# A change to a kernel

A Trainium2 kernel in Tile. Each change is traced through the code before it is run; then its result is given, and at the end why.

## The inputs

From the reference program:

~~~python
D_MODEL = 1024
BATCH = 1
SEQ = 512
DEPTH = 2
SSM_GROUP = 16
N_GROUPS = D_MODEL // SSM_GROUP
SSM_STATE = 64
N_HEADS = 16
HEAD_DIM = D_MODEL // N_HEADS
ATTN_DIM = N_HEADS * HEAD_DIM
D_FF = 4 * D_MODEL
Q_BLOCK = 128
N_A_LAYERS = DEPTH // 2
N_B_LAYERS = DEPTH - N_A_LAYERS
RMS_EPS = 1e-6
DT_MIN = 1e-3
DT_MAX = 1e-1
DEPTH_2 = 1
MEM_LEN = 256
DIFF_HEADS = 8
DIFF_HEAD_DIM = 64
DIFF_V_DIM = 2 * DIFF_HEAD_DIM
DIFF_QK_WIDTH = DIFF_HEADS * 2 * DIFF_HEAD_DIM
DIFF_WIDTH = DIFF_HEADS * DIFF_V_DIM
CONV_WIDTH = D_MODEL
CONV_K = 3
MEM_HEADS = 4
MEM_HEAD_DIM = 256
MEM_WIDTH = MEM_HEADS * MEM_HEAD_DIM
N_BRANCH = 3
D_FF_2 = 4 * D_MODEL
NORM_EPS = 1e-6
MASK_VALUE = -1e30
SPLIT_SIZES = (DIFF_QK_WIDTH, DIFF_QK_WIDTH, DIFF_WIDTH, 3 * CONV_WIDTH, MEM_WIDTH, N_BRANCH * D_MODEL)
SPLIT_POINTS = tuple(int(v) for v in np.cumsum(SPLIT_SIZES)[:-1])
PROJ_WIDTH = int(sum(SPLIT_SIZES))
_drawn_inputs = setup_inputs
def setup_inputs(seed=0):
    out = dict(first_inputs(seed))
    for name, value in second_inputs(seed + 1).items():
        if name != "x":
            out[name + "_2"] = value
    return out
def setup_inputs(seed=0):
    import zlib
    import numpy as np
    out = dict(_drawn_inputs(seed))
    spreads = {}
    factors = {'ssm_a_re': 64.0,
     'norm_mem_g_2': 8.0,
     'q_norm_g_2': 6.577,
     'k_norm_g_2': 6.163,
     'lam_k1_2': 2.997,
     'lam_q2_2': 24.141,
     'lam_k2_2': 64.0,
     'subln_g_2': 11.855,
     'mq_norm_g_2': 8.0,
     'mk_norm_g_2': 8.0,
     'norm_mlp_g_2': 3.802}
    for name, (base, spread) in spreads.items():
        noise = np.random.default_rng([zlib.crc32(name.encode()), seed]).standard_normal(out[name].shape)
        drawn = base * np.exp(spread * noise) if base else spread * noise
        out[name] = __import__('jax').numpy.asarray(drawn.astype(out[name].dtype))
    for name, factor in factors.items():
        out[name] = (out[name] * factor).astype(out[name].dtype)
    return out
~~~

## The kernel

This version passes the check below. Parts that the changes do not touch are left out, as marked.

~~~python
import math
from contextlib import ExitStack
import numpy as np
import concourse.bass as bass
import concourse.tile as tile
from concourse import mybir
F32 = mybir.dt.float32
F32R = mybir.dt.float32r
I32 = mybir.dt.int32
AF = mybir.ActivationFunctionType
ALU = mybir.AluOpType
AX = mybir.AxisListType
P = 128
S = 512
D = 1024
M = 256
EPS = 1e-6
NEG = -1e30
MAGIC = 12582912.0
LAM_INIT = 0.8 - 0.6 * math.exp(-0.3 * 0)
AHEAD = 2
UBUFS = 10
SQ = (0, 1, 2, 3)
WH = (3, 5, 7)
WO = (4, 6, 8)
NT = (1, 2, 3, 5, 7)
NF = (1, 2, 5)
NM = (2, 3, 4)
PAIR = "pair"
FG = 2
EA = ("a11", "s1", "a12")
SW = ("woo",)
N0 = (-16, -11, -10, -9, -8, -7, -6, -6, -4, -4, -3, -1)
N1 = (-10, -7, -6, -5, -4, -4, -3, -3, -2, -2, -1, 0)
LEAD = (N0, N1)
WB = 16
ME = ("PE", "Activation")
TB = 75 - WB
WE = {"1": 1, "2": 0, "3": 1, "4": 1, "a11": 0, "s1": 0, "a12": 0, "s2": 0, "a22": 0, "s4": 0, "s3": 0}
PAIRED = (0, 4, 1, 5, 2, 6, 3, 7)
EM = 0
VX = (0, 0)
DF = (1,)
WL = (1, 1)
FILL = (9, 0, 2, 0, 1, 1, 0, 0, 2, 3, 0, 1, 1, 0, 1, 1, 0, 0, 0, 0, 2, 0, 1, 1, 0, 0, 0, 0, 0, 1, 0, 0, 2, 0, 1, 1, 0, 0, 1, 0, 0, 0, 0, 0, 6, 0, 2, 2, 0, 2, 6, 5, 1, 3)
MULT, ADD, SUB, MAX, MIN = ALU.mult, ALU.add, ALU.subtract, ALU.max, ALU.min
C_MSK, C_SH, C_SF, C_LT, C_HM, C_END = 0, 128, 176, 224, 230, 246
GAINS = ("mlp0", "mlp1", "kv", "mix1", "fin", "mix2", "mlp2", "mem")
G_OFF = {n: 8 * i for i, n in enumerate(GAINS)}
O_QN, O_KN, O_SUB, O_MQ, O_MK, O_BG, O_CW, O_BF, O_END = 64, 65, 66, 67, 69, 71, 95, 119, 120
def const_pack():
    c = np.zeros((P, C_END), np.float32)
    r = np.arange(P)
    c[:, C_MSK:C_MSK + 128] = np.where(r[None, :] > r[:, None], NEG, 0.0)
    for h in range(2):
        c[64 * h:64 * h + 64, C_SH + 16 + h] = 1.0
    c[:, C_SF + 16] = 1.0
    k = (r % 64) // 16
    c[:, C_LT + 0] = k == 2
    c[:, C_LT + 1] = k == 3
    c[:, C_LT + 2] = k < 2
    c[:, C_LT + 3] = -1.0 * (k == 0)
    c[:, C_LT + 4] = -1.0 * (k == 1)
    c[:, C_LT + 5] = k > 1
    for h in range(16):
        c[:, C_HM + h] = r % 16 == h
    return c
def bc_pack():
    b = np.zeros((64, 2, 8, 128), np.float32)
    for m in range(8):
        for o in (0, 32):
            b[o + 2 * m, 0, m, 0:64] = 1.0
            b[o + 2 * m + 1, 0, m, 64:128] = 1.0
            b[o + m, 1, m, :] = 1.0
    return b
def layout(**a):
    o = {}
    f = lambda k: np.asarray(a[k])
    c = np.ascontiguousarray
    o["cst"] = const_pack()
    o["idb"] = np.concatenate([np.eye(P), np.kron(np.eye(8), np.ones((16, 16)))], axis=1).astype(np.float32)
    o["bcs"] = bc_pack()
    x = f("x")[0]
    o["xT"] = c(x.T.reshape(8, P, S).transpose(1, 0, 2))
    o["xU"] = c(x.reshape(64, 8, 64, 16)[:, ::-1].transpose(1, 3, 2, 0).reshape(P, 64, 64))
    o["memT"] = c(f("mem_2")[0].T.reshape(8, P, M).transpose(1, 0, 2))
    def pair(v):
        return v.reshape((32, 2, 64) + v.shape[2:]).transpose(
            (1, 2, 0) + tuple(range(3, 1 + v.ndim))).reshape((P, 32) + v.shape[2:])
    pa = np.empty((P, 3, 32), np.float32)
    pa[:, 0] = pair(np.broadcast_to(f("ssm_log_dt")[0][:, None], (64, 64)))
    pa[:, 1] = pair(f("ssm_a_re")[0])
    pa[:, 2] = pair(f("ssm_a_im")[0])
    o["spA"] = pa
    o["spB"] = np.stack([pair(f("ssm_b_re")[0]), pair(f("ssm_b_im")[0])], axis=1)
    o["spC"] = np.stack([pair(f("ssm_c_re")[0].transpose(0, 2, 1)),
                         pair(f("ssm_c_im")[0].transpose(0, 2, 1))], axis=1)
    gd = np.zeros((P, 2, 64), np.float32)
    gd[:16, 0] = f("mix_norm")[0].reshape(64, 16).T
    gd[:16, 1] = f("ssm_d")[0].reshape(64, 16).T
    o["gd"] = gd
    gb = f("mix_norm")[0].reshape(32, 2, 16).transpose(1, 0, 2)
    o["gB"] = c(np.repeat(gb, 64, axis=0))
    col = lambda v: v.reshape(-1, P).T
    pc = np.zeros((P, O_END), np.float32)
    for n, v in zip(GAINS, (f("mlp_norm")[0], f("mlp_norm")[1], f("kv_norm"), f("mix_norm")[1], f("final_norm"),
                            f("norm_mix_g_2")[0], f("norm_mlp_g_2")[0], f("norm_mem_g_2")[0])):
        pc[:, G_OFF[n]:G_OFF[n] + 8] = col(v)
    pc[:, O_QN] = np.tile(f("q_norm_g_2")[0], 2)
    pc[:, O_KN] = np.tile(f("k_norm_g_2")[0], 2)
    pc[:, O_SUB] = f("subln_g_2")[0]
    pc[:, O_MQ:O_MQ + 2] = col(f("mq_norm_g_2")[0])
    pc[:, O_MK:O_MK + 2] = col(f("mk_norm_g_2")[0])
    pc[:, O_BG:O_BG + 24] = col(f("b_gate_2")[0])
    for i in range(3):
        pc[:, O_CW + 8 * i:O_CW + 8 * i + 8] = col(f("conv_w_2")[0][i])
    pc[:, O_BF] = np.tile(f("b_f"), 8)
# ... lines 118 to 120 left out
    def stat(w):
        kk, n = w.shape
        return c(w.reshape(kk // D, 8, P, n // P, P).transpose(3, 0, 2, 1, 4))
    def mov(w):
        return c(w.reshape(4, 2, P, 2, S).transpose(3, 0, 2, 1, 4))
    wg = f("ssm_w_glu")[0].reshape(4, 8, 2, 16, 2 * D).transpose(0, 2, 1, 3, 4).reshape(D, 2 * D)
    o["glu"] = stat(wg)
    for l in range(2):
        o[f"w1_{l}"] = stat(f("mlp_w1")[l])
        o[f"w2_{l}"] = stat(f("mlp_w2")[l])
    o["w1_2"] = stat(f("w_mlp_in_2")[0])
    o["w2_2"] = stat(f("w_mlp_out_2")[0])
# ... lines 133 to 135 left out
    o["wf"] = stat(np.tile(kvf[:, 2 * D:], (1, 8)))
# ... lines 137 to 149 left out
class Ctx:
    def __init__(self, nc, tc, a):
        self.nc, self.tc, self.a = nc, tc, a
        self.es, self.pe_ = ExitStack(), ExitStack()
        self.cp = self.pool(self.es, "cp", 1)
        self.wp = self.pool(self.es, "wp", 2)
        self.sm = self.pool(self.es, "sm", 2)
        self.zp = self.pool(self.es, "zp", 16)
        self.pm = self.pool(self.es, "pm", 2, space=bass.MemoryType.PSUM)
        self.tp = self.pa = None
        self.due = []
        self.rest = nc.vector
        self.n = 0
    def pool(self, es, n, b, **k):
        return es.enter_context(self.tc.tile_pool(name=n, bufs=b, **k))
    def close(self):
        self.pe_.close()
        self.es.close()
    def nm(self, s):
        self.n += 1
        return f"{s}_{self.n}"
    def t(self, s="t", dt=F32):
        return self.tp.tile([P, S], dt, tag="t", name=self.nm(s), bufs=TB - UBUFS)
    def u(self, s="u", dt=F32):
        return self.tp.tile([P, S], dt, tag="u", name=self.nm(s), bufs=UBUFS)
    def x(self, s, dt=F32R):
        return self.zp.tile([P, S], dt, tag="z", name=self.nm(s))
    def ps(self, s="ps"):
        return self.pa.tile([P, S], F32, tag="at", name=self.nm(s))
    def psum(self, bufs, banks=0):
        self.pe_.close()
        self.pa = self.pool(self.pe_, "pa", bufs, space=bass.MemoryType.PSUM, reuse_waits="tile")
        if banks:
            t = [self.pa.tile([P, S], F32, tag=f"bank{i}", name=self.nm("bank"), bufs=1) for i in range(5)]
            self.bank = [(t[2 * i], t[2 * i + 1], t[4][:, 256 * i:256 * i + 256]) for i in range(2)]
    def acc(self, s="acc"):
        return self.pm.tile([P, S], F32, tag="acc", name=self.nm(s))
    def macc(self, s="macc"):
        return self.pq.tile([P, S], F32, tag="mem", name=self.nm(s))
    def load_consts(self):
        nc = self.nc
        self.cst = self.cp.tile([P, C_END], F32, name="cst")
        d = self.cp.tile([P, 256], F32, name="idb")
        nc.sync.dma_start(d, self.a["idb"])
        self.ident, self.blk = d[:, 0:128], d[:, 128:256]
        self.ones = self.cp.tile([P, 128], F32, name="ones")
        nc.vector.memset(self.ones, 1.0)
        self.pc = self.cp.tile([P, O_END], F32, name="pcol")
        self.cr = self.cp.tile([P, 256 + C_LT - C_SH], F32R, name="cstr")
        self.ident_r, self.mask_r, self.sel = self.cr[:, 0:128], self.cr[:, 128:256], self.cr[:, 256:]
    def load_more(self):
        nc = self.nc
        nc.sync.dma_start(self.cst, self.a["cst"])
        nc.scalar.copy(self.ident_r, self.ident)
        nc.scalar.copy(self.mask_r, self.cst[:, C_MSK:C_MSK + 128])
        nc.scalar.copy(self.sel, self.cst[:, C_SH:C_LT])
    def gain(self, n):
        return self.pc[:, G_OFF[n]:G_OFF[n] + 8]
# ... lines 208 to 220 left out
    def rsqrt(self, out, ms, pool, shape):
        y = pool.tile(shape, F32, name=self.nm("rq_y"), tag=f"rq_y{shape[1]}")
        p = pool.tile(shape, F32, name=self.nm("rq_p"), tag=f"rq_p{shape[1]}")
        self.newton(out, ms, y, p)
    def exp(self, out, x, pool, shape):
        v = self.nc.vector
        w = shape[1]
        mk = lambda n, dt=F32: pool.tile(shape, dt, name=self.nm(n), tag=f"{n}{w}")
        k, r, acc, xc, sc = mk("ek"), mk("er"), mk("ea"), mk("ex"), mk("es", I32)
# ... lines 230 to 239 left out
    def hilo(self, src, hi, lo):
        self.nc.scalar.copy(hi, src)
        self.nc.vector.tensor_tensor(lo, src, hi.bitcast(F32), SUB)
    def raw(self, ap):
        w = self.wp.tile([P, 8, 128], F32, tag="wraw", name=self.nm("wraw"), bufs=4)
        self.nc.sync.dma_start(w.rearrange("p a b -> p (a b)"), ap.rearrange("p a b -> p (a b)"))
        return w
    def plan(self):
        o = [("glu", (m + d, 0), None) for m in range(8) for d in (8, 0)]
        two = lambda n, m0, c=0: o.extend((n, ((m, c), (m + 1, c)), PAIR) for m in range(m0, m0 + 8, 2))
        def mlp(n):
            for c in range(4):
                o.extend((f"w1_{n}", (8 * c + m, 0), None) for m in PAIRED)
                two(f"w2_{n}", 0, c)
        mlp(0)
        v = lambda n, half, g: o.extend((n, (half, kp), g) for kp in range(4))
# ... lines 256 to 283 left out
        self.order, self.used, self.now, self.ready, self.steps, self.at = o, 0, 0, {}, [], []
        t = 0
        for i, (name, idx, x) in enumerate(o):
            self.at.append(t)
            if x == PAIR:
                self.steps.extend((t + d, i, f) for d, f in zip(LEAD[o[i - 1][2] == PAIR], self.combine(i, name, idx)))
                t += 7
            else:
                d = 4 * AHEAD
                for b, y in ((1, 4), (2, 5)):
                    if i >= b and o[i - b][2] == PAIR and (b == 1 or o[i - 1][2] != PAIR):
                        d = y
                self.steps.append((t - d, i, lambda i=i, name=name, idx=idx, x=x: self.parts(i, name, idx, x)))
# ... lines 297 to 299 left out
    def parts(self, i, name, idx, gain):
        ap = self.a[name][idx]
        w = self.raw(ap)
        if gain is not None:
            sh = list(ap.shape)
            o = sh[1] * idx[1]
            f = w.rearrange("p a b -> p (a b)").rearrange("p (a b) -> p a b", a=sh[1])
            g = self.gain(gain)[:, o:o + sh[1]] if sh[1] < 8 else self.gain(gain)
            self.nc.gpsimd.tensor_tensor(f, f, g.unsqueeze(2).to_broadcast(sh), MULT)
        hl = [self.narrow(w[:, 4 * j:4 * j + 4], self.rest) for j in range(2)]
        self.ready[i] = tuple([x[j] for x in hl] for j in range(2))
    def narrow(self, w, e):
        hi, lo = (self.hp.tile([P, S], F32R, tag="w", name=self.nm(n), bufs=WB) for n in ("whi", "wlo"))
        x, y = (t.rearrange("p (a b) -> p a b", b=128) for t in (hi, lo))
        self.nc.scalar.copy(x, w)
        e.tensor_tensor(y, w, x.bitcast(F32), SUB)
        return hi, lo
    def combine(self, i, name, idx):
# ... lines 318 to 320 left out
        def load():
            for o in range(2):
                ap = self.a[name][idx[o]]
                if name[:2] == "w2":
                    for k in range(2):
                        q[o + 1, k + 1] = self.t("pw")
                        self.nc.sync.dma_start(q[o + 1, k + 1], ap[:, 4 * k:4 * k + 4].rearrange("p a b -> p (a b)"))
                else:
                    w = self.raw(ap).rearrange("p a b -> p (a b)")
                    q[o + 1, 1], q[o + 1, 2] = w[:, 0:S], w[:, S:2 * S]
        def parts(n, key):
            def do():
                hi, lo = r[n] = [self.hp.tile([P, S], F32R, tag="w", name=self.nm(n), bufs=WB) for n in ("whi", "wlo")]
                self.nc.scalar.copy(hi, q[key])
                W[n].tensor_tensor(lo, q[key], hi.bitcast(F32), SUB)
            return do
        def sub(n, out, x, y, op=SUB):
            def do():
                if out not in q:
                    q[out] = self.u("ws")
                W[n].tensor_tensor(q[out], q[x], q[y], op)
            return do
        W = {n: (v, g_)[x] for n, x in WE.items()}
# ... lines 344 to 346 left out
    def supply(self, t):
        self.now = max(self.now, t)
        while self.steps and self.steps[-1][0] <= self.now:
            self.steps.pop()[2]()
    def weights(self, key):
        assert self.order[self.used] == key, (self.order[self.used], key)
        self.supply(self.at[self.used])
        self.used += 1
        return self.ready.pop(self.used - 1) if key[2] != PAIR else self.ready[self.used - 1]
    def later(self, n, fn):
        self.due.append([n, fn])
    def tick(self):
        now = []
        for d in self.due:
            d[0] -= 1
            if d[0] <= 0:
                now.append(d)
        self.due = [d for d in self.due if d[0] > 0]
        for d in now:
            d[1]()
    def flush(self):
        while self.due:
            self.tick()
    def group(self, name, idx, xs, fold=None, p=None):
        p, run = self.begin(name, idx, xs, fold, p)
        run(0, 8 * len(idx))
        return p
    def begin(self, name, idx, xs, fold=None, p=None):
        pe = self.nc.tensor
        self.tick()
        p = self.acc() if p is None else p
        last = 8 * len(idx) - 1
        w = {}
        def run(k0, k1):
            for i in range(k0, k1):
                if i // 8 not in w:
                    w[i // 8] = self.weights((name, idx[i // 8], fold))
                hi, lo = w[i // 8]
                k = i % 8
                if k and k % 2 == 0:
                    self.supply(self.now + 1)
                xh, xl = xs[0][i], xs[1][i]
                c = slice(128 * (k % 4), 128 * (k % 4) + 128)
                wh, wl = hi[k // 4][:, c], lo[k // 4][:, c]
                pe.matmul(p, wh, xh, start=i == 0, stop=False)
                pe.matmul(p, wh, xl, start=False, stop=False)
                pe.matmul(p, wl, xh, start=False, stop=i == last)
        return p, run
    def tokens(self, name, xs, half, fold=None, each=None):
        pe = self.nc.tensor
        acc = [self.ps("acv") for _ in range(4)]
# ... lines 398 to 412 left out
    def pair(self, name, idx, B, h1, h2, add, early=False):
        self.tick()
        w = self.weights((name, idx, PAIR))
        L, H = slice(0, 256), slice(256, 512)
        X, Y, Z, V = self.ps("sx")[:, L], self.ps("sy")[:, L], self.ps("sz")[:, L], self.acc("sv")[:, L]
        o = {11: h1[:, L], 12: h1[:, H], 21: h2[:, L], 22: h2[:, H]}
        seen = set()
        prods = {"a11": (X, 11, True, (11,)), "s1": (Y, "t1", True, (22,)), "a12": (Z, 21, True, (11,)),
                 "s2": (X, "t2", False, (12,)), "a22": (V, "t4", True, (21,)), "s4": (Y, 22, False, (12,)),
                 "s3": (X, "t3", False, (21, 22))}
        seq = [(a, range(4)) for a in prods]
        if early:
            seq = [(a, range(3)) for a in EA] + [(a, (3,)) for a in EA] + [x for x in seq if x[0] not in EA]
        for a, ks in seq:
            p, b, start, into = prods[a]
            hi, lo = w[a]
            for k in ks:
                xh, xl = B[b, k]
                c = slice(128 * k, 128 * k + 128)
                for i, (l, r) in enumerate(((hi, xh), (hi, xl), (lo, xh))):
                    self.nc.tensor.matmul(p, l[:, c], r, start=start and k == i == 0, stop=k == 3 and i == 2,
                                          skip_group_check=True)
            if k < 3:
                continue
            for q in into:
                add(o[q], p, q not in seen)
                seen.add(q)
            if a != "s3":
                self.supply(self.now + 1)
    def fresh(self, o, p, first):
        if first:
            self.nc.scalar.copy(o, p)
        else:
            self.nc.vector.tensor_tensor(o, p, o, ADD)
    def pair_new(self, name, idx, B, n="pn", early=False):
        o = self.t(n), self.t(n)
        self.pair(name, idx, B, *o, self.fresh, early)
        return o
    def quarters(self, B, k, e1, e2, make, e=None):
        v = e or self.nc.vector
        L, H = slice(0, 256), slice(256, 512)
# ... lines 454 to 466 left out
        B[11, k] = x, y
# ... lines 468 to 470 left out
        acc = [self.u("ssum") for _ in sums]
# ... lines 472 to 475 left out
                self.hilo(h[m], a, b)
            else:
                s_.activation(a, h[m], AF.Copy, scale=g[:, m:m + 1])
                v.scalar_tensor_tensor(b, h[m], g[:, m:m + 1], a.bitcast(F32), MULT, SUB)
            hi.append(a)
            lo.append(b)
            for i, (f, e) in enumerate(sums):
                q = sq[(len(sums) * m + i) % 4] if m else acc[i]
                s_.activation(q, h[m], AF.Square, scale=1.0 if f is None else f[:, m:m + 1])
                if m:
                    e.tensor_tensor(acc[i], acc[i], q, ADD)
        return (hi, lo), acc
    def halves(self, x, e):
        hi, lo = self.t("sh", F32R), self.t("sl", F32R)
        self.nc.scalar.copy(hi, x)
        e.tensor_tensor(lo, x, hi.bitcast(F32), SUB)
        return hi, lo
    def colsum(self, acc):
        p = self.ps("csum")
        for t in range(4):
            for i, x in enumerate(acc):
                self.nc.tensor.matmul(p[:, 2 * t:2 * t + 2], x[:, 128 * t:128 * t + 128], self.ones_r[:, 0:2],
                                      start=i == 0, stop=i == 1)
        return p[:, 0:8].rearrange("p (t x) -> p t x", x=2)[:, :, 0]
    def allsum(self, acc):
        p = self.ps("rbp")
        for i, x in enumerate(acc):
            self.nc.tensor.matmul(p, self.ones_r, x, start=i == 0, stop=i == 1)
        return p
    def small(self, n, w=4):
        return self.sm.tile([P, w], F32, tag=f"{n}{w}", name=self.nm(n))
    def diag(self, col):
        v = self.nc.vector
        dg, r = [], self.sm.tile([P, 2, 4], F32R, name=self.nm("dgc"), tag="dgc")
        v.tensor_copy(r[:, 0], col)
        v.tensor_tensor(r[:, 1], col, r[:, 0].bitcast(F32), SUB)
        for i in range(2):
            dg.append(self.t("dg", F32R))
            v.tensor_tensor(dg[i].rearrange("p (t q) -> p t q", q=P), self.ident.unsqueeze(1).to_broadcast([P, 4, P]),
                            r[:, i].bitcast(F32).unsqueeze(2).to_broadcast([P, 4, P]), MULT)
        return dg
    def bcast(self, dg, name="rb"):
        p = self.allsum(dg)
        rb = self.t(name)
        self.nc.scalar.copy(rb, p)
        return rb
    def rcol(self, p):
        ms, rc = self.small("ms"), self.small("rc")
        self.nc.vector.tensor_scalar(ms, p, 1.0 / D, EPS, MULT, ADD)
        self.rsqrt(rc, ms, self.sm, [P, 4])
        return rc
    def glu(self, x, zs):
        v, s_ = self.nc.vector, self.nc.scalar
        for m in range(8):
            early = self.ps if m < 2 else self.acc
            pg = self.group("glu", [(8 + m, 0)], zs, p=early())
            th = self.t("th")
            s_.activation(th, pg, AF.Tanh, scale=0.5)
            pv = self.group("glu", [(m, 0)], zs, p=early())
            v.scalar_tensor_tensor(th, th, 1.0, pv, ADD, MULT)
            v.scalar_tensor_tensor(x[m], th, 0.5, x[m], MULT, ADD)
        return x
    def mlp(self, h, n, out=None):
        v, s_, g_, pe = self.nc.vector, self.nc.scalar, self.nc.gpsimd, self.nc.tensor
        xs, (sq,) = self.split(h, self.gain(f"mlp{n}"), ((None, EM and g_ or v),))
        R, F, B, wait = {}, {}, {}, []
        L, H = slice(0, 256), slice(256, 512)
        def n0():
            R["q"] = self.halves(sq, g_)
        def n1():
            R["d"] = self.diag(self.rcol(self.colsum(R["q"])))
        def n2():
            R["b"] = self.bcast(R["d"])
            while wait:
                hidden(*wait.pop(0))
        for i, f in zip(NM, (n0, n1, n2)):
            self.later(i, f)
        def cut(src, n, k, o):
            if (n, k) not in B:
                B[n, k] = self.t(n, F32R), self.t(n, F32R)
            a, b = (x[:, 256 * o:256 * o + 256] for x in B[n, k])
            s_.copy(a, src)
            v.tensor_tensor(b, src, a.bitcast(F32), SUB)
            return a, b
        def hidden(src, k, half):
            e = self.t("e")
            v.scalar_tensor_tensor(e, src, 0.0, R["b"], MAX, MULT)
            s_.activation(e, e, AF.Square)
            if not half:
                t = self.u("t1")
                F[k] = e, t
                B[11, k] = cut(e[:, L], "b1t", k, 0)
                v.tensor_tensor(t[:, L], e[:, H], e[:, L], SUB)
                B["t1", k] = cut(t[:, L], "b1t", k, 1)
                return
            e1, t = F.pop(k)
            x, y = self.t("b2", F32R), self.t("b2", F32R)
            self.hilo(e, x, y)
            B[21, k], B[22, k] = (x[:, L], y[:, L]), (x[:, H], y[:, H])
            z = self.u("t2")
            v.tensor_tensor(z[:, L], e[:, H], t[:, L], SUB)
            v.tensor_tensor(z[:, H], e[:, L], z[:, L], SUB)
            x, y = self.t("t24", F32R), self.t("t24", F32R)
            self.hilo(z, x, y)
            B["t2", k], B["t4", k] = (x[:, L], y[:, L]), (x[:, H], y[:, H])
            v.tensor_tensor(t[:, H], e1[:, H], e[:, H], SUB)
            B["t3", k] = cut(t[:, H], "t3t", k // 2, k % 2)
        add = lambda o, p, first: v.tensor_tensor(o, p, o, ADD)
        with self.tc.manual_schedule(engines={getattr(mybir.EngineType, e) for e in ME}):
            for c in range(4):
                B.clear()
                first = []
                if c == 0 and FG:
                    first = [self.begin(f"w1_{n}", [(m, 0)], xs) for m in PAIRED[:FG]]
                    for r in ((0, 6), (6, 8)):
                        for x in first:
                            x[1](*r)
                for m in PAIRED:
                    p = first.pop(0)[0] if first else self.group(f"w1_{n}", [(8 * c + m, 0)], xs)
                    if "b" in R:
                        hidden(p, m % 4, m // 4)
                    else:
                        u = self.t("u")
                        s_.copy(u, p)
                        wait.append((u, m % 4, m // 4))
                for m in range(0, 8, 2):
                    self.pair(f"w2_{n}", ((m, c), (m + 1, c)), B, h[m], h[m + 1], add)
                    if c == 3 and out is not None:
                        self.nc.sync.dma_start(out[:, m], h[m])
                        self.nc.sync.dma_start(out[:, m + 1], h[m + 1])
    def scores(self, pairs, s):
        pe = self.nc.tensor
        X, Y, Z = self.bank[s]
        out = [Y[:, 0:128], Z, Y[:, 128:512], X]
        for qb in (1, 3, 0, 2):
            L = 128 * (qb + 1)
            for i, (l, r) in enumerate(pairs):
                pe.matmul(out[qb], l[:, 128 * qb:128 * qb + 128], r[:, 0:L], start=i == 0, stop=False,
                          skip_group_check=True)
            pe.matmul(out[qb][:, L - 128:L], self.ident_r, self.mask_r, start=False, stop=True,
                      skip_group_check=True)
        return out
    def softmax(self, sc, scale=None):
        v, s_ = self.nc.vector, self.nc.scalar
        X, Y, Z = (self.t(n) for n in ("px", "py", "pz"))
        o = [Y[:, 0:128], Z[:, 0:256], Y[:, 128:512], X]
        nm, su, rs = self.small("nm"), self.small("su"), self.small("rs")
        nm2 = nm if scale is None else self.small("nm2")
        for qs in ((1,), (3, 0, 2)) if scale is not None else ((1,), (3,), (0,), (2,)):
            for qb in qs:
                v.tensor_reduce(nm[:, qb:qb + 1], sc[qb], AX.X, MAX, negate=True)
            if scale is not None:
                c = slice(1, 2) if len(qs) == 1 else slice(0, 4)
                v.tensor_tensor(nm2[:, c], nm[:, c], scale[:, c], MULT)
            for qb in qs:
                c = slice(qb, qb + 1)
                s_.activation(o[qb], sc[qb], AF.Exp, bias=nm2[:, c], scale=1.0 if scale is None else scale[:, c],
                              accum_out=su[:, c])
        v.reciprocal(rs, su)
        return o, rs
    def transposed(self, pr, s, z=None):
        pe = self.nc.tensor
        X, Y, Z = self.bank[s]
        Z = Z if z is None else z
        o = [X, Y[:, 0:384], Z, Y[:, 384:512]]
        for kb in (0, 1, 3, 2):
            for qb in range(kb, 4):
                pe.transpose(o[kb][:, 128 * (qb - kb):128 * (qb - kb) + 128],
                             pr[qb][:, 128 * kb:128 * kb + 128], self.ident)
        hl = []
        for p, w in ((X, 512), (Y, 512), (Z, 256)):
            a, b = (self.t(n, F32R)[:, :w] for n in ("ph", "pl"))
            self.hilo(p, a, b)
            hl.append((a, b))
        return [hl[0], tuple(x[:, 0:384] for x in hl[1]), hl[2], tuple(x[:, 384:512] for x in hl[1])]
    def pv(self, o, pt, vh, vl):
        pe = self.nc.tensor
        for kb in range(4):
            ah, al = pt[kb]
            d = o[:, 128 * kb:512]
            pe.matmul(d, vh[kb], ah, start=kb == 0, stop=False, skip_group_check=True)
            pe.matmul(d, vh[kb], al, start=False, stop=False, skip_group_check=True)
            pe.matmul(d, vl[kb], ah, start=False, stop=kb == 3, skip_group_check=True)
    def normed(self, h, rb, g=None):
        v, xs = self.nc.vector, ([], [])
        def each(kp):
            for m in (2 * kp, 2 * kp + 1):
                n = self.u("xn")
                if g is None:
                    v.tensor_tensor(n, h[m], rb(), MULT)
                else:
                    v.scalar_tensor_tensor(n, h[m], g[:, m:m + 1], rb(), MULT, MULT)
                make = self.x if kp < 3 else lambda s: self.t(s, F32R)
                x, y = make("nh"), make("nl")
                self.hilo(n, x, y)
                xs[0].append(x)
                xs[1].append(y)
        return xs, each
    def token_parts(self, acc, rc):
        v, s_ = self.nc.vector, self.nc.scalar
        vh, vl = [], []
        for t in range(4):
            a, b = self.t("vh", F32R), self.t("vl", F32R)
            s_.activation(a, acc[t], AF.Copy, scale=rc[:, t:t + 1])
            v.scalar_tensor_tensor(b, acc[t], rc[:, t:t + 1], a.bitcast(F32), MULT, SUB)
            vh.append(a)
            vl.append(b)
        return vh, vl
# ... lines 684 to 696 left out
    def pv2(self, o, pt, vs):
        pe = self.nc.tensor
        for kb in range(4):
            ah, al = pt[kb]
            c = slice(128 * kb, 512)
            pe.matmul(o[:, c], vs[kb], ah, start=kb == 0, stop=False, skip_group_check=True)
            pe.matmul(o[0:64, c], vs[kb][:, 0:64], al, start=False, stop=kb == 3, skip_group_check=True)
    def fox(self, h):
# ... lines 705 to 709 left out
        N = {}
        hd = self.dp.tile([8, P, S], F32, name="hd")
        def n0():
            N["q"] = self.halves(sq, v)
            for m in range(8):
                nc.sync.dma_start(hd[m], h[m])
        def n1():
            N["c"] = self.rcol(self.colsum(N["q"]))
            N["d"] = self.diag(N["c"])
        def n2():
            N["b"] = self.bcast(N["d"])
        for i, f in zip(NF, (n0, n1, n2)):
            self.later(i, f)
        acc = self.tokens("wv", xs, 0, "kv")
# ... lines 724 to 739 left out
        L, R = self.t("L"), self.t("R")
# ... lines 741 to 784 left out
        def outputs():
            for i in range(2):
                part.append(self.begin("wo", [(i, 0)], (oh, ol)))
            for i in range(2):
                for k in range(0, 6, 2):
                    part[i][1](k, k + 2)
                    yield
            for i in range(2):
                part[i][1](6, 7)
                yield
        def fillers():
            for m in range(2, 8):
                yield from keys(m)
                yield from queries(m)
            yield from outputs()
# ... lines 800 to 802 left out
        def head(n):
            m, i = n // 2, n % 2
            k, q = kq[m][i], kq[m][2 + i]
            return self.softmax(self.scores([(q, k), (qb_[m % 2][i], kb_[m % 2][i])], i))
# ... lines 807 to 809 left out
        self.psum(1, 5)
        self.rest = WL[0]and g_ or v
        with self.tc.manual_schedule(engines={mybir.EngineType.PE}):
            sf = head(0)
# ... lines 814 to 850 left out
    def square_parts(self, z, fast=False):
        g_ = self.nc.gpsimd
        q, hi, lo = self.t("sq"), self.t("qh", F32R), self.t("ql", F32R)
        self.nc.scalar.activation(hi, z, AF.Square)
        if fast:
            self.nc.scalar.activation(q, z, AF.Square)
        else:
            g_.tensor_tensor(q, z, z, MULT)
        g_.tensor_tensor(lo, q, hi.bitcast(F32), SUB)
        return hi, lo
    def rms(self, qs, half, width, put, back=True, when=WH):
# ... lines 862 to 864 left out
        R = {}
        def sums():
            p = self.ps("rsum")
            n = 2 * len(qs)
            for k in range(n):
                o = c + 16 - w * (k // 2)
                pe.matmul(p[0:32, :], self.sel[:, o:o + 32], qs[k // 2][k % 2], start=k == 0, stop=k == n - 1)
            R["s"] = self.t("rsum")
            nc.scalar.copy(R["s"][0:32], p[0:32, :])
        def columns():
            p = self.ps("rcol")
            for t in range(4):
                pe.transpose(p[:, 32 * t:32 * t + 32], R["s"][0:32, 128 * t:128 * t + 128], self.ident[0:32, 0:32])
            r = R["c"] = self.sm.tile([P, 4, 32], F32, tag="rsqr", name=self.nm("rsqr"))
            nc.gpsimd.memset(r, 0.0)
            ms, y, z = (self.sm.tile([P, 4, 8], F32, tag=n, name=self.nm(n))[:, :, 0:nr] for n in ("rsqm", "rsqy", "rsqz"))
            v.tensor_scalar(ms, p[:, 0:128].rearrange("p (t r) -> p t r", r=32)[:, :, 0:nr], 1.0 / width, EPS, MULT, ADD)
            self.newton(r[:, :, 0:nr], ms, y, z)
            if not back:
                put(r, None)
        def rows():
            put(R["c"], self.rows_back(R["c"], 4))
        for i, f in zip(when, (sums, columns, rows) if back else (sums, columns)):
            self.later(i, f)
    def rows_back(self, r, n):
        p = self.ps("rback")
        for t in range(n):
            self.nc.tensor.transpose(p[0:32, 128 * t:128 * t + 128], r[:, t], self.ident)
        rh = self.t("rh", F32R)
        w = 128 * n
        self.nc.scalar.copy(rh[0:32, :w], p[0:32, :w])
        self.nc.vector.tensor_tensor(rh[32:64, :w], p[0:32, :w], rh[0:32, :w].bitcast(F32), SUB)
        return rh
    def rbc(self, rh, i, full, n=S):
        p = self.ps("rbc")
        b = self.bcs[(1 if full else 0) + i // 4][0:64, 128 * (i % 4):128 * (i % 4) + 128]
        self.nc.tensor.matmul(p[:, :n], b, rh[0:64, :n], start=True, stop=True)
        return p[:, :n]
    def ssm(self, es):
# ... lines 904 to 912 left out
        BUFS = {"zr": 2, "zi": 2, "vr": 2, "vi": 2, "wt": 2}
        def qt(n, tag=None, dt=F32):
            tag = tag or n
            return (vq if tag in ("vr", "vi", "vx", "y") else zq).tile([P, 8, 128], dt, name=self.nm(n), tag=tag, bufs=BUFS.get(tag, 1))
        self.scratch, self.past = lambda n, tag: qt(n, tag, F32R), 0
        pa = sp.tile([P, 3, 32], F32, name="spA")
        nc.sync.dma_start(pa, a["spA"])
        gd = sp.tile([P, 2, 64], F32, name="gd")
# ... lines 921 to 924 left out
        def fill():
            for _ in range(next(fills)):
                next(mem, None)
# ... lines 928 to 937 left out
        self.room = lambda n, q: sp.tile([P, 16, 64], F32R, name=n, tag=f"xu{q}", bufs=1)
        for q in range(4):
            t = sp.tile([P, 16, 64], F32, name=f"xu{q}", tag=f"xu{q}", bufs=1)
# ... lines 941 to 947 left out
        ldt, are, aim = pa[:, 0], pa[:, 1], pa[:, 2]
        T = sp.tile([P, 8, 256], F32, name="tt")
        hr, hi = (sp.tile([P, 8, 128], F32, name=f"hb{j}") for j in range(2))
        cb = sp.tile([P, 2, 8, 32], F32, name="cb")
        r8s = [sp.tile([P, 8, 64], F32, name=f"r8{i}") for i in range(2)]
# ... lines 953 to 961 left out
        def small(n, w):
            return sp.tile([P, w], F32, name=n)
        pr_ = self.ps("ssps")
        for q in range(4):
            sq = qt("sq", ("zr", "zi")[q % 2]).rearrange("p a b -> p (a b)").rearrange("p (g c) -> p g c", c=64)
            s_.activation(sq, xu[q], AF.Square)
            for i in range(2):
                pe.matmul(pr_, self.blk, sq[:, 8 * i:8 * i + 8].rearrange("p g c -> p (g c)"),
                          start=q == i == 0, stop=q == 3 and i == 1)
            if q % 2:
                fill()
# ... lines 973 to 986 left out
        W = 3 * 32
# ... lines 988 to 1016 left out
        lr, li, ls = (sp.tile([P, 9, 32], F32, name=n) for n in ("lr", "li", "ls"))
        m1, m2 = s2.tile([P, 4, 32], F32, name="m1", tag="kt"), s2.tile([P, 4, 32], F32, name="m2", tag="dg", bufs=1)
# ... lines 1019 to 1023 left out
        be = sp.tile([P, 2, 32], F32, name="be")
# ... lines 1025 to 1046 left out
        lb = [sp.tile([P, 8, 32], F32, name=f"lb{i}") for i in range(3)]
# ... lines 1048 to 1058 left out
        tab = [sp.tile([P, 2, 32, 8], F32, name=f"tab{i}") for i in range(3)]
        tlm = sp.tile([P, 32, 8], F32, name="tlm")
# ... lines 1061 to 1066 left out
        def tw(n, b=1):
            return s2.tile([P, 8, 64], F32, name=self.nm(n), tag=n, bufs=b)
        def cmul(e, re, im, tmp, tmp2, view, f, g):
            e.tensor_tensor(view(re), f[2], g[0], MULT)
            e.tensor_tensor(view(tmp), f[0], g[1], MULT)
            if tmp2 is not tmp:
                e.tensor_tensor(view(tmp2), f[1], g[2], MULT)
            e.tensor_tensor(im, re, tmp, ADD)
            if tmp2 is tmp:
                e.tensor_tensor(view(tmp2), f[1], g[2], MULT)
            e.tensor_tensor(re, re, tmp2, SUB)
# ... lines 1078 to 1081 left out
        def inputs(Q):
            zr, zi, x = qt("zr"), qt("zi"), qt("zx")
            cmul(v, zr, zi, x, qt("zy"), f4, [lv(t, 0, Q) for t in lb], [bv(t[:, gs(Q)]) for t in (bre, bd, bs)])
            st[Q]["z"] = (zr, zi)
        def scale(Q):
            (v if Q < 2 else g_).tensor_tensor(xu[Q], xu[Q], rU.unsqueeze(1).to_broadcast([P, 16, 64]), MULT)
        def tables(Q):
            ec, es_, x, r8 = tw("ec", 2), tw("es", 2), tw("tx"), r8s[Q % 2]
            vw = lambda t: t.rearrange("p g (a b) -> p g a b", b=8)
            hb_ = lambda t: t[:, gs(Q)].unsqueeze(3).to_broadcast([P, 8, 8, 8])
            lb_ = lambda t: t[:, gs(Q)].unsqueeze(2).to_broadcast([P, 8, 8, 8])
            cmul(g_, ec, es_, x, x, vw, [hb_(t) for t in th], [lb_(t) for t in tl])
            s_.copy(r8[:, :, 1:], rho8[:, 8 * Q:8 * Q + 8].unsqueeze(2).to_broadcast([P, 8, 63]))
            st[Q]["e"] = (ec, es_, r8)
        def outputs(Q):
            vr, vi, x = qt("vr"), qt("vi"), qt("vx")
            cmul(g_, vr, vi, x, x, f4, [lv(t, 1, Q) for t in (lr, li, ls)],
                 [bv(t[:, gs(Q)]) for t in (cre, cd, cs_)])
            st[Q]["v"] = (vr, vi)
        def ztaps(Q):
# ... lines 1102 to 1116 left out
            kk = s2.tile([P, 16, 16], F32, name=self.nm("kk"), tag="kk")
            kts = []
            for hf in range(2):
# ... lines 1120 to 1124 left out
                kt = s2.tile([P, 128], F32, name=self.nm("kt"), tag="kt")
# ... lines 1126 to 1146 left out
        def taps(Q):
            kk = st[Q]["k"]
            dg = s2.tile([16, 16, 16], F32, name=self.nm("dg"), tag="dg", bufs=1)
            v.tensor_tensor(dg, self.ident[0:16, 0:16].unsqueeze(1).to_broadcast([16, 16, 16]),
                            dU[0:16, 16 * Q:16 * Q + 16].unsqueeze(2).to_broadcast([16, 16, 16]), MULT)
            v.tensor_tensor(kk[0:16], kk[0:16], dg, ADD)
            for j in range(8):
                nc.sync.dma_start(T[16 * (7 - j):128, j, :], kk[0:16 * (j + 1)].rearrange("p g c -> p (g c)"))
# ... lines 1155 to 1197 left out
        def gelu(Q):
            y = st[Q]["y"]
            zt = [s2.tile([P, S], F32, name=self.nm("zt"), tag="zt") for _ in range(2)]
            for hf in range(2):
                p = self.acc("zp")
                for i in range(4):
                    pe.transpose(p[:, 128 * i:128 * i + 128], y[:, 4 * hf + i], self.ident)
                for g2 in range(2):
                    src = p.rearrange("p (j g c) -> p j g c", g=2, c=64)[:, :, g2]
                    dst = zt[g2].rearrange("p (c j) -> p j c", j=8)[:, 4 * hf:4 * hf + 4]
                    s_.activation(dst, src, AF.Gelu_apprx_tanh)
            st[Q]["t"] = zt
        def parts(Q):
            for zt in st[Q]["t"]:
                x, y = self.x("zh"), self.x("zl")
                self.hilo(zt, x, y)
                zh.append(x)
                zl.append(y)
# ... lines 1216 to 1270 left out
    def mem_kv(self):
        nc, v, s_, g_, pe, a = self.nc, self.nc.vector, self.nc.scalar, self.nc.gpsimd, self.nc.tensor, self.a
        self.mkd = self.dp.tile([4, P, S], F32, name="mkd")
        self.mvd = self.dp.tile([4, P, S], F32, name="mvd")
        mt, first = [], None
        for i in range(4):
            t = self.mp.tile([P, 2, M], F32, tag="mt", name=self.nm("mt"), bufs=4)
# ... lines 1278 to 1281 left out
        tmp = lambda n: self.mp.tile([P, S], F32, tag="mtmp", name=self.nm(n), bufs=3)
        def colsums(p, q, o, first, last):
            for t in range(2):
                for j in range(2):
                    pe.matmul(p[:, o + t:o + t + 1], q[:, M * j + 128 * t:M * j + 128 * t + 128], self.ones[:, 0:1],
                              start=first and j == t == 0, stop=last and j == 1, skip_group_check=True)
        qa = None
        for i in range(4):
# ... lines 1290 to 1297 left out
        ms, rc, mks = (self.cp.tile(sh, F32, name=n) for n, sh in (("mms", [P, 2]), ("mrc", [P, 2]), ("mks", [P, 2, 4])))
        def norm():
            p = self.macc("mcs")
            colsums(p, qa, 0, True, True)
            v.tensor_scalar(ms, p[:, 0:2], 1.0 / D, EPS, MULT, ADD)
            self.rsqrt(rc, ms, self.sm, [P, 2])
        yield
        late = None
        for h in range(4):
            z = tmp("mz")
            for j in range(2):
# ... lines 1309 to 1311 left out
                for k in range(8):
                    pe.matmul(p[:, :M], w[:, k], x[k], start=k == 0, stop=k == 7)
                    if k % 2 and k < 7:
                        yield
                s_.copy(z[:, M * j:M * j + M], p[:, :M])
                if j and late is not None:
                    late()
                    late = None
# ... lines 1320 to 1325 left out
            def late(q=q, h=h):
                p = self.macc("msum")
                colsums(p, q, 0, True, True)
                s_.copy(mks[:, :, h], p[:, 0:2])
# ... lines 1330 to 1332 left out
        VE = [(v, g_)[i] for i in VX]
        hi, lo = [], []
        for i in range(4):
# ... lines 1336 to 1339 left out
            l = self.mp.tile([P, S], F32R, tag="mt" if i else "mtmp", name=self.nm("vxl"), bufs=4 if i else 3)
# ... lines 1341 to 1345 left out
        for half in range(2):
            acc = [self.macc("mv") for _ in range(2)]
            for kp in range(4):
                w = self.raw(a["wmv"][half, kp]).rearrange("p a b -> p (a b)")
                wl = self.wp.tile([P, 8, 128], F32R, tag="wraw", name=self.nm("wmvl"), bufs=4).rearrange("p a b -> p (a b)")
# ... lines 1351 to 1353 left out
                for kk in range(2):
                    k, c = 2 * kp + kk, slice(S * kk, S * kk + S)
                    for t in range(2):
                        r = slice(128 * t, 128 * t + 128)
                        for i, (x_, w_) in enumerate(((hi, wh), (hi, wl), (lo, wh))):
                            pe.matmul(acc[t], x_[k][:, r], w_[:, c], start=k == i == 0, stop=k == 7 and i == 2)
                    if k < 7:
                        yield
# ... lines 1362 to 1366 left out
    def second(self, h):
# ... lines 1368 to 1371 left out
        gg = self.cp.tile([P, 8], F32, name="gg")
# ... lines 1373 to 1383 left out
        sc_ = self.cp.tile([P, 4 + 24], F32, name="scaled")
# ... lines 1385 to 1394 left out
        N = {}
        ms = self.small("ms2", 8)
        r1, r2, rc = self.small("r1"), self.small("r2"), self.small("r12")
        def n0():
            N["q1"] = self.halves(sq1, v)
            N["q2"] = self.halves(sq2, v)
        def n1():
            v.tensor_scalar(ms[:, 0:4], self.colsum(N["q1"]), 1.0 / D, EPS, MULT, ADD)
            self.rsqrt(r1, ms[:, 0:4], self.sm, [P, 4])
        def n2():
            v.tensor_tensor(ms[:, 4:8], r1, r1, MULT)
            v.tensor_tensor(ms[:, 4:8], ms[:, 4:8], self.colsum(N["q2"]), MULT)
            v.tensor_scalar(ms[:, 4:8], ms[:, 4:8], 1.0 / D, EPS, MULT, ADD)
            self.rsqrt(r2, ms[:, 4:8], self.sm, [P, 4])
            v.tensor_tensor(rc, r1, r2, MULT)
            N["d"] = self.diag(rc)
        def n3():
            N["b"] = self.bcast(N["d"], "rb12")
            N["d1"] = self.diag(r1)
        def n4():
            rb1 = self.bcast(N["d1"], "rb1")
            for m in range(8):
                x2 = self.t("x2")
                v.scalar_tensor_tensor(x2, h[m], gf[:, m:m + 1], rb1, MULT, MULT)
                nc.sync.dma_start(self.x2d[m], x2)
        for i, f in zip(NT, (n0, n1, n2, n3, n4)):
            self.later(i, f)
        acc = self.tokens("wvd", xs, 0)
        vh, vl = self.token_parts(acc, rc)
        xn, each = self.normed(h, lambda: N["b"], gg)
        acc = self.tokens("wvd", xs, 1, None, each)
        vd = self.dp.tile([8, P, S], F32, name="vd")
# ... lines 1427 to 1434 left out
        def steps(run):
            for k in range(0, 8, 2):
                if k == 4:
                    self.tick()
                run(k, k + 2)
                if k < 6:
                    yield
# ... lines 1442 to 1474 left out
        def gate(br, m):
            p, run = self.begin("win", [(56 + 8 * br + m, 0)], xs)
            yield from steps(run)
            th = self.t("th")
            s_.activation(th, p, AF.Tanh, scale=0.5, bias=sc_[:, 4 + 8 * br + m:5 + 8 * br + m])
            ths[br, m] = th
            yield
# ... lines 1482 to 1497 left out
        def fillers():
            for n in range(9, 16):
                yield from project(n)
            for m in range(8):
                yield from gate(0, m)
            for m in range(8):
                yield from mqueries(m)
        more = fillers()
        def fill(n):
            for _ in range(n):
                next(more, None)
        def scored(hd, s):
            q, k, l = qk[hd][s]
            return self.scores([(q, k), (q, l)], s)
        def softmaxed(hd, s, sc):
            return self.softmax(sc, cols[hd // 2][:, :, 2 * (hd % 2) + s])
        oraw, osq, oh, ol = [], [], [], []
        self.rest = WL[1] and g_ or v
        with self.tc.manual_schedule(engines={mybir.EngineType.PE}):
            for n in range(9):
# ... lines 1518 to 1563 left out
        mkr = self.cp.tile([P, 2, 32], F32, name="mksr")
        g_.memset(mkr, 0.0)
        y, q = (self.sm.tile([P, 2, 4], F32, name=self.nm(n), tag=n) for n in ("mny", "mnq"))
        self.newton(mkr[:, :, 0:4], mks, y, q)
        while len(zm) < 8:
            fill(1)
            if len(zm) in (3, 6) and len(oh) < 4 * (len(zm) // 3):
                for hd in range(len(oh), len(oh) + 4):
                    p = self.rbc(N["o", hd // 4], hd % 4, True)
# ... lines 1573 to 1580 left out
        X = {}
        L, H = slice(0, 256), slice(256, 512)
# ... lines 1583 to 1604 left out
        mrd = self.dp.tile([8, P, S], F32, name="mrd")
# ... lines 1606 to 1657 left out
        def fill(n):
            for _ in range(n):
                jobs.pop(0)()
# ... lines 1661 to 1725 left out
        def merges(w, src, make, br, after=lambda k: None):
            if w in SW:
                B = {}
# ... lines 1729 to 1746 left out
        def merged(m, br, p):
            th = ths.pop((br, m))
            v.scalar_tensor_tensor(th, th, 1.0, p, ADD, MULT)
            if br == 2:
                x = self.t("mrg")
                nc.sync.dma_start(x, mrd[m])
                mrg.append(x)
            v.tensor_tensor(mrg[m], mrg[m], th, ADD)
# ... lines 1755 to 1757 left out
        BO = {}
        merges("wco", ys, self.x if "wco" in SW else tr, 1, lambda k: "woo" in SW and self.quarters(BO, k, mrg[2 * k], mrg[2 * k + 1], tr))
        out = []
        for m in range(8):
# ... lines 1762 to 1764 left out
        if "woo" in SW:
            add = lambda o, p, first: v.scalar_tensor_tensor(o, p, 0.5, o, MULT, ADD)
            for m in range(0, 8, 2):
                self.pair("woo", ((m, 0), (m + 1, 0)), BO, out[m], out[m + 1], add, m == 0)
        else:
            ms_, _ = self.split(mrg)
# ... lines 1771 to 1774 left out
INS = ("cst", "idb", "bcs", "xT", "xU", "memT", "spA", "spB", "spC", "gd", "gB", "pcol", "lamv", "glu", "w1_0", "w2_0", "w1_1",
       "w2_1", "w1_2", "w2_2", "wk", "wv", "wf", "wq", "wo", "win", "wvd", "wmk", "wmv", "wao", "wco", "wmo", "woo")
def program(nc, tc, a):
    K = Ctx(nc, tc, a)
    K.load_consts()
    K.plan()
    K.dp = K.es.enter_context(tc.tile_pool(name="dp", bufs=1, space=bass.MemoryType.DRAM))
    with ExitStack() as es:
        K.x2d = K.dp.tile([8, P, S], F32, name="x2d")
        with tc.manual_schedule(engines={mybir.EngineType.PE}):
            zs = K.ssm(es)
    with ExitStack() as es:
        K.hp = K.pool(es, "hp", WB, reuse_waits="tile")
        K.ones_r = K.pool(es, "op", 1, reuse_waits="tile").tile([P, 128], F32R, name="ones_r")
# ... lines 1789 to 1803 left out
def kernel(**inputs):
# ... lines 1805 to 1809 left out
    for n in INS:
        a[n] = nc.dram_tensor(n, arrays[n].shape, mybir.dt.from_np(arrays[n].dtype), kind="ExternalInput").ap()
    a["y"] = nc.dram_tensor("y", (P, 8, S), F32, kind="ExternalOutput").ap()
# ... lines 1813 to 1818 left out
~~~

## The check

Each version is built for the chip and then run in the instruction-level simulator with its race detector on. The run must end, and the outputs must be finite and agree with the reference within bounds. A version can fail by a data race, a semaphore race, a deadlock, NaN or inf, wrong values, a read of memory that it has not written, or a refusal by the build. The simulator fills memory that was never written with NaN and refuses most reads of bytes that still belong to an earlier tile. Tile gives a tile its slot at its first write; tiles of one tag take their slots in the order in which the code first writes them, while other ready work may be reordered; a deadlock over slots is found when the kernel is built.

## Change 1, to the kernel above

~~~diff
--- before.py
+++ after.py
@@ -25,8 +25,9 @@
 WO = (4, 6, 8)
 NT = (1, 2, 3, 5, 7)
 NF = (1, 2, 5)
-NM = (2, 3, 4)
+NM = (1, 2, 3)
 PAIR = "pair"
+NM2 = (1, 3, 4)
 FG = 2
 EA = ("a11", "s1", "a12")
 SW = ("woo",)
@@ -38,7 +39,7 @@
 TB = 75 - WB
 WE = {"1": 1, "2": 0, "3": 1, "4": 1, "a11": 0, "s1": 0, "a12": 0, "s2": 0, "a22": 0, "s4": 0, "s3": 0}
 PAIRED = (0, 4, 1, 5, 2, 6, 3, 7)
-EM = 0
+EM = 1
 VX = (0, 0)
 DF = (1,)
 WL = (1, 1)
@@ -548,7 +549,7 @@
             R["b"] = self.bcast(R["d"])
             while wait:
                 hidden(*wait.pop(0))
-        for i, f in zip(NM, (n0, n1, n2)):
+        for i, f in zip(NM if n < 2 else NM2, (n0, n1, n2)):
             self.later(i, f)
         def cut(src, n, k, o):
             if (n, k) not in B:
@@ -585,7 +586,7 @@
             for c in range(4):
                 B.clear()
                 first = []
-                if c == 0 and FG:
+                if c == 0 and n == 2 and FG:
                     first = [self.begin(f"w1_{n}", [(m, 0)], xs) for m in PAIRED[:FG]]
                     for r in ((0, 6), (6, 8)):
                         for x in first:
@@ -599,7 +600,7 @@
                         s_.copy(u, p)
                         wait.append((u, m % 4, m // 4))
                 for m in range(0, 8, 2):
-                    self.pair(f"w2_{n}", ((m, c), (m + 1, c)), B, h[m], h[m + 1], add)
+                    self.pair(f"w2_{n}", ((m, c), (m + 1, c)), B, h[m], h[m + 1], add, m == 0 and c < EM)
                     if c == 3 and out is not None:
                         self.nc.sync.dma_start(out[:, m], h[m])
                         self.nc.sync.dma_start(out[:, m + 1], h[m + 1])
~~~

### Trace

1. Hunks in order.
 - `NM` becomes (1, 2, 3) and `NM2 = (1, 3, 4)` is new. They set the tick on which n0, n1 and n2 of `mlp` are emitted.
 - `EM = 1` moves the `split` sum of squares from Vector to GpSimd (tag "u" tile `acc`). It also bounds `c < EM`.
 - The `later` loop picks `NM` for n < 2, else `NM2`.
 - The two-group opening (`begin` with ranges (0,6), (6,8)) stays only for n == 2. It touches tag "acc" in PSUM and tag "w".
 - `pair` in `mlp` gets `early` for m == 0, c == 0. It touches the banks of X, Y, Z, V, tag "w" and the B entries.

2. Ticks for n = 0 and 1. `first` stays empty, so every m goes through `group`, whose `begin` calls `self.tick()` before its matmuls. Tick 1 (m=0) emits n0 and `R["q"]`. Tick 2 (m=4) emits n1, which reads `R["q"]` and writes `R["d"]`. Tick 3 (m=1) emits n2, which reads `R["d"]` and sets `R["b"]`. Is `wait` right? Groups m=0 and m=4 found no "b" and appended (u,0,0) and (u,0,1). n2 drains them in that order, so `F[0]` is stored before `F.pop(0)`. The third group calls `hidden` directly, with k=1, half 0. Middle (m=2, half 0) and last (m=7, half 1, k=3) trips keep the half order. All dictionary reads follow their writes.

3. Ticks for n = 2. The two `begin` calls tick twice: n0 on tick 1, nothing on tick 2. The loop pops both prepared accumulators without a tick and queues two entries. The third group ticks n1 and then queues a third entry; the fourth ticks n2, drains three, and calls `hidden` directly. `R["q"]` precedes n1 by two ticks, which closes it. The comparison `n < 2` needs an integer n; `plan` calls `mlp(0)`, while the calls in `program` are left out.

4. Does dropping the opening for n < 2 disturb the weight order? `weights` asserts `self.order[self.used] == key`. Single groups request PAIRED in sequence 0, 4, 1, 5, and `plan` lists `for m in PAIRED`. That matches, and one weight set is consumed at a time instead of two. Each set holds 4 "w" tiles; with a lead of 8 steps about three sets live, 12 of 16 slots.

5. PSUM "acc" has 2 slots. Group 0 is evacuated by `s_.copy(u, p)`, emitted before group 2's first write. PE order is group 0, csum, group 1, rbp, group 2. Csum needs `halves`, whose Activation copy is emitted at tick 1 ahead of group 0's copy. Rbp needs `diag` from Vector. All of these point backwards in emission order, so PE and Activation held in order make no cycle.

6. `EM = 1`: `e.tensor_tensor(acc[i], acc[i], q, ADD)` on GpSimd. The operands are SBUF tiles: `acc` is a "u" tile and q is written by an Activation Square. The `sq` list is left out, though its tiles are Activation outputs. The Trainium skill forbids GpSimd PSUM, and none is here. The sum is elementwise, so each core reads its own partitions, and Tile orders q against reuse. `halves(sq, g_)` then reads `sq` through Activation and GpSimd under tracked dependencies.

7. Tag "t", 49 slots: does the new order hold more at once? For n < 2 the waiting u tiles fall from 3 to 2. The halves live from tick 1 to 2, the diagonals from 2 to 3. For n = 2 the two halves arrive one tick earlier, when no u tile is yet waiting; at tick 3 and after the population is as before. No growth at the peak.

8. `early` in `pair`: seq is a11, s1, a12 with k 0..2, then k = 3 of each, then s2, a22, s4, s3. Are their weights ready? The preceding order entry is a w1 group (not PAIR), so `LEAD[0]` = N0 applies, whose last lead is -1. `weights` supplies up to t, so all listed steps have run whatever order `combine` gives them. Seven products use 14 of 16 "w" slots.

9. B entries: EA reads (11,k), ("t1",k) and (21,k). All are filled by `hidden` for k 0..3 before the m loop, since the last w1 group called it directly.

10. Accumulation: X, Y, Z are separate `[P, S]` fp32 tiles, one 2 KiB bank each. The Trainium skill's PSUM page says a first matmul's clear reaches only its own bank, so interleaving three open groups is safe. `start` fires only at k == i == 0, once per product. `if k < 3: continue` withholds `add` until k = 3, so `into` runs once per product.

11. Slot cycle from `early`? The supply calls remain six, now after all EA matmuls rather than after a11. The next pair's "w" writes therefore wait on matmuls already emitted on PE. Order improves, and no wait points forward. V is still first written after Z.

12. Forecast: no fault was found. The riskiest new access is the early read of w["a12"] and B at k = 0..2, closed by N0 ending at -1 and `hidden` preceding the pairs. What remains is unseen scheduling around the left-out lines. The version should pass.

Verdict before the run: it passes the check (chance of passing: 91 in 100).

### Result

The version passed the check.

## Why change 1 passed

A near version deadlocked:

~~~text
DeadlockException: Deadlock detected!
Tile rsqr_2932_14362 (needed by I-14363, InstMemset from kernel.py::879) is waiting for a slot of tag 'rsqr' of pool 'sm' (bufs=2); all of that tag's slots are held by rsqr_2743_13573, rsqr_2821_13889.
Tile acc_416_2305 (needed by I-2372, InstMatmult from kernel.py::391) is waiting for a slot of tag 'acc' of pool 'pm' (bufs=2); all of that tag's slots are held by acc_412_2299, acc_415_2304.
[cut]
~~~

From that version to this one:

~~~diff
--- before.py
+++ after.py
@@ -26,7 +26,8 @@
 NT = (1, 2, 3, 5, 7)
 NF = (1, 2, 5)
-NM = (2, 4, 5)
+NM = (1, 2, 3)
 PAIR = "pair"
-FG = 3
+NM2 = (1, 3, 4)
+FG = 2
 EA = ("a11", "s1", "a12")
 SW = ("woo",)
@@ -39,5 +40,5 @@
 WE = {"1": 1, "2": 0, "3": 1, "4": 1, "a11": 0, "s1": 0, "a12": 0, "s2": 0, "a22": 0, "s4": 0, "s3": 0}
 PAIRED = (0, 4, 1, 5, 2, 6, 3, 7)
-EM = 0
+EM = 1
 VX = (0, 0)
 DF = (1,)
@@ -549,5 +550,5 @@
             while wait:
                 hidden(*wait.pop(0))
-        for i, f in zip(NM, (n0, n1, n2)):
+        for i, f in zip(NM if n < 2 else NM2, (n0, n1, n2)):
             self.later(i, f)
         def cut(src, n, k, o):
@@ -586,5 +587,5 @@
                 B.clear()
                 first = []
-                if c == 0 and FG:
+                if c == 0 and n == 2 and FG:
                     first = [self.begin(f"w1_{n}", [(m, 0)], xs) for m in PAIRED[:FG]]
                     for r in ((0, 6), (6, 8)):
@@ -600,5 +601,5 @@
                         wait.append((u, m % 4, m // 4))
                 for m in range(0, 8, 2):
-                    self.pair(f"w2_{n}", ((m, c), (m + 1, c)), B, h[m], h[m + 1], add)
+                    self.pair(f"w2_{n}", ((m, c), (m + 1, c)), B, h[m], h[m + 1], add, m == 0 and c < EM)
                     if c == 3 and out is not None:
                         self.nc.sync.dma_start(out[:, m], h[m])
~~~

The easiest place to break is the two-slot tag "acc", `self.pm = self.pool(self.es, "pm", 2, ...)`. The opening calls `begin` for `PAIRED[:FG]`, then runs `(0, 6)` on every opened group before `(6, 8)` on any. PE is held in code order by `ME`.

With `FG = 2`, the two open accumulators fill exactly two slots, both finish, and the loop reads them before the third group writes. The change also limits this to `n == 2`; in the other layers `group` finishes one accumulator and its reader is emitted before the third needs a slot.

The near version had `FG = 3` and opened in every layer. The third accumulator's first matmul stood on PE before k 6 and 7 of the first two, so neither could finish, be read or free its slot. The message says this: acc_416 waits at a matmul, the slots held by acc_412 and acc_415. The numbering fits: with `NM = (2, 4, 5)` the second tick emits n0, whose two `halves` tiles take 413 and 414. The rsqr wait is likely downstream; the message is cut.

The deciding rule, open accumulators at most the slots, comes from the code and the message. The prior passing kernel was protected by `FG = 2`.

On a chip. No chip run of this version is shown, and a pass in the simulator leaves that open.

The trace in hindsight. Step 5 came nearest: it counted two "acc" slots and ordered the writes, but only for single groups. The `n == 2` opening, which holds both slots across interleaved runs, was never counted against them; step 3 followed only its ticks.

Step 10 is false in "once per product": `start=start and k == i == 0` fires for four products (a11, s1, a12, a22); s2, s4 and s3 have start False.

Step 11 is false in "after all EA matmuls": the first supply follows a11's k = 3, with three matmuls each of s1 and a12 still to come. Its later writes still wait only on matmuls already emitted.

Step 4's three live sets rest partly on left-out lines of `plan`. The pass settles, in the simulator, the doubts about early weights and the GpSimd sum.

To carry over. When a change opens several PSUM accumulation groups before finishing any, on an engine held in code order, count the open accumulators against the tag's slots and check that each reader can run before the first write of the group that needs its slot.
